# A change to a kernel

A Trainium2 kernel in Tile. Each change is traced through the code before it is run; then its result is given, and at the end why.

## The inputs

From the reference program:

~~~python
D_MODEL = 1024
BATCH = 1
SEQ = 1024
DEPTH = 1
HEAD_DIM = 64
FOX_HEADS = 8
FOX_WIDTH = FOX_HEADS * HEAD_DIM
DIFF_HEADS = 4
DIFF_QK_DIM = 64
DIFF_V_DIM = 2 * DIFF_QK_DIM
DIFF_WIDTH = DIFF_HEADS * DIFF_V_DIM
MIX_WIDTH = FOX_WIDTH + DIFF_WIDTH
D_FF = ((8 * D_MODEL + 767) // 768) * 256
BLOCK_Q = 128
EPS = 1e-6
NEG_INF = -1e30
SPLIT_SIZES = (
    FOX_WIDTH,
    FOX_WIDTH,
    FOX_WIDTH,
    FOX_HEADS,
    2 * DIFF_HEADS * DIFF_QK_DIM,
    2 * DIFF_HEADS * DIFF_QK_DIM,
    DIFF_WIDTH,
)
IN_WIDTH = sum(SPLIT_SIZES)
MIX_WIDTH_2 = D_MODEL
POOL_WIDTH = MIX_WIDTH_2 // 2
POOL_WINDOWS = (2, 4, 8, 16)
N_POOL_GROUPS = len(POOL_WINDOWS)
POOL_GROUP = POOL_WIDTH // N_POOL_GROUPS
NA_WIDTH = MIX_WIDTH_2 - POOL_WIDTH
NA_HEAD_DIM = 64
NA_HEADS = NA_WIDTH // NA_HEAD_DIM
GRID_W = 64
WIN_ROWS = 8
WIN_COLS = 16
COL_BLOCK = 16
COL_BAND = 2 * WIN_COLS
N_COL_BLOCKS = GRID_W // COL_BLOCK
D_FF_2 = 4 * D_MODEL
IN_WIDTH_2 = POOL_WIDTH + 3 * NA_WIDTH
def setup_inputs(seed=0):
    out = dict(first_inputs(seed))
    for name, value in second_inputs(seed + 1).items():
        if name != "x":
            out[name + "_2"] = value
    return out
def setup_inputs(seed=0):
    import zlib
    import numpy as np
    out = dict(_drawn_inputs(seed))
    spreads = {}
    factors = {'lambda_k1': 3.017,
     'lambda_q2': 3.182,
     'diff_norm_g': 4.685,
     'ffn_norm_g': 4.048,
     'norm_mix_g_2': 4.786,
     'norm_mlp_g_2': 3.349,
     'final_g_2': 2.875}
    for name, (base, spread) in spreads.items():
        noise = np.random.default_rng([zlib.crc32(name.encode()), seed]).standard_normal(out[name].shape)
        drawn = base * np.exp(spread * noise) if base else spread * noise
        out[name] = __import__('jax').numpy.asarray(drawn.astype(out[name].dtype))
    for name, factor in factors.items():
        out[name] = (out[name] * factor).astype(out[name].dtype)
    return out
~~~

## The kernel

This version passes the check below. Parts that the changes do not touch are left out, as marked.

~~~python
from contextlib import ExitStack
import numpy as np
import concourse.bass as bass
import concourse.tile as tile
from concourse import mybir
from concourse.masks import make_identity
from concourse._compat import with_exitstack
F32 = mybir.dt.float32
F32R = mybir.dt.float32r
AF = mybir.ActivationFunctionType
ALU = mybir.AluOpType
PSUM = bass.MemoryType.PSUM
DRAM = bass.MemoryType.DRAM
P = 128
NT = 8
NK = 8
S = 1024
EPS = 1e-6
NEG = -1e30
LAM_INIT = 0.2
BIG = 3.0e38
def f32(ap):
    return ap.bitcast(F32)
class Weights:
    def __init__(self, k, raw_pool, depth):
        self.k, self.raw_pool, self.depth = k, raw_pool, depth
        self.todo, self.loaded = [], []
        self.pool_low = False
    def add(self, aps):
        self.todo += aps
    def prefetch(self, depth=None):
        while self.todo and len(self.loaded) < (depth or self.depth):
            ap = self.todo.pop(0)
            n = ap.shape[-1]
            raw = self.raw_pool.tile([P, 2112], F32, tag="raw", name="raw")
            self.k.nc.sync.dma_start(raw[:, :n], ap)
            self.loaded.append((raw, n))
    def ring(self, *pools):
        self.slots = [p for p, n in pools for _ in range(n)]
    def get(self):
        self.prefetch(1)
        raw, n = self.loaded.pop(0)
        out, m = [], n // 2
        for k in range(2):
            pool = self.slots.pop(0)
            self.slots.append(pool)
            h = pool.tile([P, max(m, 1024)], F32R, tag="wh", name="wh")
            l = pool.tile([P, max(m, 1024)], F32R, tag="wl", name="wl")
            self.k.split(h[:, :m], l[:, :m], raw[:, k * m:(k + 1) * m], self.pool_low)
            out.append((h[:, :m], l[:, :m]))
        self.prefetch()
        return out
class Kern:
    def __init__(self, tc, ctx, a):
        self.tc, self.nc, self.a = tc, tc.nc, a
        nc = self.nc
        self.const = ctx.enter_context(tc.tile_pool(name="const", bufs=1))
        self.raw = ctx.enter_context(tc.tile_pool(name="rawp", bufs=2))
        self.sm = ctx.enter_context(tc.tile_pool(name="small", bufs=8))
        self.ps = ctx.enter_context(tc.tile_pool(name="ps", bufs=4, space=PSUM))
        self.dram = ctx.enter_context(tc.tile_pool(name="scr", bufs=1, space=DRAM))
        self.ident = self.const.tile([P, P], F32, name="ident")
        make_identity(nc, self.ident)
        self.mhalf = self.const.tile([P, 1], F32, name="mhalf")
        nc.vector.memset(self.mhalf, -0.5)
        self.w = Weights(self, self.raw, 2)
    def one(self):
        return self.ps.tile([P, 512], F32, tag="one", name="one", bufs=8)
    def stat(self, n=1):
        return self.sm.tile([P, n], F32, tag=f"st{n}", name="st")
    def split(self, h, l, src, pool=False):
        self.nc.scalar.activation(h, src, AF.Copy)
        (self.nc.gpsimd if pool else self.nc.vector).tensor_tensor(l, src, f32(h), ALU.subtract)
    def rstd(self, ss, width):
        v = self.stat()
        self.nc.vector.tensor_scalar(v, ss, 1.0 / width, EPS, ALU.mult, ALU.add)
        r = self.stat()
        self.nc.gpsimd.tensor_tensor(r, v, self.mhalf, ALU.pow)
        return r
    def rms(self, y, x, g, out=None, width=1024):
        ss = self.stat()
        self.nc.scalar.activation(y, x, AF.Square, accum_out=ss)
        r = self.rstd(ss, width)
        self.nc.vector.scalar_tensor_tensor(y if out is None else out, x, r, g, ALU.mult, ALU.mult)
    def gain(self, pool, i, name):
        g = pool.tile([P, 1024], F32, tag=name, name=name, bufs=1)
        self.nc.sync.dma_start(g, self.a["gains"][i:i + 1, :].partition_broadcast(P))
        return g
    def to_act(self, y, t):
        nc = self.nc
        actH, actL = self.act
        for b in range(2):
            ps = self.one()
            for j in range(4):
                k = 4 * b + j
                nc.tensor.transpose(ps[:, j * P:(j + 1) * P], y[:, k * P:(k + 1) * P], self.ident)
            v = ps.rearrange("p (k t) -> p k t", t=P)
            self.split(actH[:, 4 * b:4 * b + 4, t * P:(t + 1) * P],
                       actL[:, 4 * b:4 * b + 4, t * P:(t + 1) * P], v)
    def act_tiles(self, pool):
        aH = pool.tile([P, NK, S], F32R, name="actH")
        aL = pool.tile([P, NK, S], F32R, name="actL")
        self.act = (aH, aL)
        return aH, aL
    def proj_T(self, ps, w, cols, half, part=None):
        aH, aL = self.act
        n = 0
        for j in range(2):
            wH, wL = (y.rearrange("p (k c) -> p k c", k=4) for y in w[j])
            for w_, ac in ((wH, aH), (wH, aL), (wL, aH)):
                for k in range(4):
                    if part is None or n // 8 == part:
                        self.nc.tensor.matmul(ps, lhsT=w_[:, k, cols:cols + P],
                                              rhs=ac[:, 4 * j + k, half * 512:half * 512 + 512],
                                              start=(n == 0), stop=(n == 23))
                    n += 1
    def proj_tok(self, ps, w, t):
        aH, aL = self.act
        n = 0
        for j in range(2):
            wH, wL = (y.rearrange("p (k c) -> p k c", k=4) for y in w[j])
            for w_, ac in ((wH, aH), (wL, aH), (wH, aL)):
                for k in range(4):
                    self.nc.tensor.matmul(ps, lhsT=ac[:, 4 * j + k, t * P:(t + 1) * P], rhs=w_[:, k, :],
                                          start=(n == 0), stop=(n == 23))
                    n += 1
    def down(self, x, ops, t):
        nc = self.nc
        dst = [self.one(), self.one()]
        n, last = 0, 12 * len(ops) - 2
        for aH, aL, w in ops:
            for kk in range(2):
                wH, wL = w[kk]
                for a_, w_ in ((aH, wH), (aH, wL), (aL, wH)):
                    for h in range(2):
                        nc.tensor.matmul(dst[h], lhsT=a_[:, kk, t * P:(t + 1) * P],
                                         rhs=w_[:, h * 512:(h + 1) * 512],
                                         start=(n < 2), stop=(n >= last))
                        n += 1
        for h, p_ in enumerate(dst):
            xs = x[:, t, h * 512:(h + 1) * 512]
            nc.vector.tensor_tensor(xs, p_, xs, ALU.add)
    @staticmethod
    def weave(main, fill, reserve=0.0, lead=0.0):
        pt, ft = sum(m[1] for m in main) - lead, sum(c for _, c in fill) - reserve
        fill, pd, fd, nf = list(fill), -lead, 0.0, 0
        def one():
            nonlocal fd, nf
            g, c = fill.pop(0)
            g()
            fd += c
            nf += 1
        for f, c, *need in main:
            while need and nf < need[0]:
                one()
            f()
            pd += c
            while fill and fd / ft < pd / pt and fd < ft:
                one()
        while fill:
            one()
    def qk(self, qh, ql, khl, nk):
        out = []
        for c in range(0, nk, 512):
            w = min(512, nk - c)
            ps = self.one()[:, :w]
            self.nc.tensor.matmul(ps, lhsT=qh, rhs=khl[:, c:c + w], start=True, stop=False)
            self.nc.tensor.matmul(ps, lhsT=ql, rhs=khl[:, c:c + w], start=False, stop=True)
            out.append(ps)
        return out
    def softmax_exp(self, banks, bias, e):
# ... lines 172 to 184 left out
    def load_qk(self, pool, qd, kd, hd, bufs):
        nc = self.nc
        qh = pool.tile([P, S], F32R, tag="qh", name="qh", bufs=bufs)
        ql = pool.tile([P, S], F32R, tag="ql", name="ql", bufs=bufs)
        khl = pool.tile([P, S], F32R, tag="khl", name="khl", bufs=bufs)
        e = slice(hd * 64, (hd + 1) * 64)
        for j in range(2):
            h = slice(j * 64, (j + 1) * 64)
            nc.sync.dma_start(f32(khl)[h], kd[j, e])
            nc.sync.dma_start(f32(qh)[h], qd[0, e])
            nc.sync.dma_start(f32(ql)[h], qd[1, e])
        return qh, ql, khl
    def load_v(self, pool, vd, c0, n):
        nc = self.nc
        out = []
        kts = 1024 // n
        for j in range(NT // kts):
            v = pool.tile([P, 1024], F32R, tag="v", name="v", bufs=4)
            v = v.rearrange("p (t c) -> p t c", c=n)
            nc.sync.dma_start(f32(v), vd[:, j * kts:(j + 1) * kts, c0:c0 + n])
            out += [v[:, k, :] for k in range(kts)]
        return out
    def transposes(self, pool, pair, g):
        nc = self.nc
        out = []
        for m in range(g + 1):
            ps = self.one()
            n = 0
            for kt in (2 * m, 2 * m + 1):
                for q in range(2):
                    if kt > 2 * g + q:
                        continue
                    nc.tensor.transpose(ps[:, n * P:(n + 1) * P], pair[q][:, kt * P:(kt + 1) * P], self.ident)
                    n += 1
            ph = pool.tile([P, 512], F32R, tag="pth", name="pth", bufs=4)
            pl = pool.tile([P, 512], F32R, tag="ptl", name="ptl", bufs=4)
            self.split(ph[:, :n * P], pl[:, :n * P], ps[:, :n * P])
            out.append((ph, pl))
        return out
    def head_out(self, pool, dst, ps, odd, n, view=None):
        nc = self.nc
        lo, hi = (64, 0) if odd else (0, 64)
        tmp = pool.tile([P, n], F32, tag="htmp", name="htmp", bufs=1)
        nc.scalar.activation(tmp[lo:lo + 64, :], ps[hi:hi + 64, :n], AF.Copy)
        a, b = ps[lo:lo + 64, :n], tmp[lo:lo + 64, :]
        if view:
            a, b = view(a), view(b)
        nc.vector.tensor_tensor(dst, a, b, ALU.add)
    def evac_qk(self, pool, ps, scale):
        nc = self.nc
        h = pool.tile([P, 512], F32R, tag="sh", name="sh")
        l = pool.tile([P, 512], F32R, tag="sl", name="sl")
        nc.scalar.activation(h, ps, AF.Copy, scale=scale)
        nc.vector.scalar_tensor_tensor(l, ps, scale, f32(h), ALU.mult, ALU.subtract)
        return h, l
    def norm_load(self, pool, gi):
        nc = self.nc
        xt, ys = [None] * NT, [None] * NT
        def load(t):
            xt[t] = pool.tile([P, S], F32, tag="e", name="xt", bufs=6)
            nc.sync.dma_start(xt[t], self.a["x"][t * P:(t + 1) * P, :])
        load(0)
        g = pool.tile([P, S], F32, tag="bias", name="gmix")
        nc.sync.dma_start(g, self.a["gains"][gi:gi + 1, :].partition_broadcast(P))
        load(1)
        self.w.prefetch(1)
        def norm(t):
            if t + 2 < NT:
                load(t + 2)
            ys[t] = pool.tile([P, S], F32, tag="b", name="y")
            self.rms(ys[t], xt[t], g)
        return norm, lambda t: self.to_act(ys[t], t)
    def block1_mix(self, enter_x):
        nc, tc, a = self.nc, self.tc, self.a
        mxd = [self.dram.tile([P, S], F32, name=f"mx{i}") for i in range(8)]
        vd = [self.dram.tile([P, NT, 512], F32, name=f"vd{i}") for i in range(4)]
        qd = [self.dram.tile([2, P, S], F32, name=f"q{i}") for i in range(8)]
        kd = [self.dram.tile([2, P, S], F32, name=f"k{i}") for i in range(8)]
        cd = self.dram.tile([8, S], F32, name="cd")
        pieces = [a["wv0"], a["wv"][0], a["wqk"][0], a["wqk"][1]]
        pieces += [{"v": lambda i: a["wv"][i - 1], "f": lambda i: a["wqk"][i], "d": lambda i: a["wqk"][4 + i]}[k](i)
                   for k, i in self.FILL]
        self.w.add(pieces)
        at_ctx = tc.tile_pool(name="att", bufs=2)
        at = at_ctx.__enter__()
        cT = at.tile([P, NT, 8], F32, name="cT", bufs=1)
        lam = at.tile([P, 1], F32, name="lam", bufs=1)
        tri = at.tile([P, P], F32, name="tri", bufs=1)
        gd = at.tile([P, P], F32, name="gd", bufs=1)
        at2_ctx = tc.tile_pool(name="att2", bufs=2)
        with tc.tile_pool(name="act", bufs=1, side="right") as apool, \
                tc.tile_pool(name="w1", bufs=2, side="right") as wp, \
                tc.tile_pool(name="stage", bufs=2, side="right") as st:
            self.act_tiles(apool)
            with tc.tile_pool(name="w1b", bufs=2, side="right") as wpb:
                self.w.ring((wp, 2), (wpb, 2))
                norm, trans = self.norm_load(at, 0)
                w = self.w.get()
                for t in range(NT):
                    norm(t)
                lf = at.tile([P, NT, 8], F32, name="lf", bufs=1)
                for t in range(NT + 2):
                    if t < NT:
                        trans(t)
                    if t == 4:
                        w1 = self.w.get()
                    if t >= 2:
                        self.proj_v(st, w, vd, 0, t - 2, lf)
                nc.sync.dma_start(tri, a["tri"])
                nc.sync.dma_start(gd, a["gd"][0:1, :].partition_broadcast(P))
                nc.vector.tensor_scalar(gd, gd, 1.0 - LAM_INIT, None, ALU.mult)
                self.lambda_(at, lam)
                for t in range(NT):
                    self.proj_v(st, w1, vd, 1, t, lf)
                    if t == 1:
                        finish = self.forget(at, lf, cT, cd)
                    if t == 3:
                        w = self.w.get()
                for n in range(2):
                    for f, _ in self.proj_qk(st, qd, kd, n, w):
                        f()
                    w = None
                    if n == 0:
                        w = self.w.get()
                        finish()
            at2 = at2_ctx.__enter__()
            self.w.ring((wp, 2))
            fill, done = [], {("f", 0): 0, ("f", 1): 0}
            for kind, i in self.FILL:
                if kind == "v":
                    fill += self.proj_v_all(st, vd, i)
                else:
                    fill += self.proj_qk(st, qd, kd, i if kind == "f" else 4 + i)
                done[kind, i] = len(fill)
            fox = lambda i: self.fox_pair(at, at2, i, qd[i], kd[i], vd, cd, cT, tri, mxd[i], done["f", i])
            diff = lambda h: self.diff_head(at, at2, h, qd[4 + h], kd[4 + h], vd, gd, lam, mxd[4 + h], done["d", h])
            units = fox(0) + fox(1) + diff(0) + fox(2) + diff(1) + fox(3) + diff(2) + diff(3)
            steps = self.pipeline(units)
            cut = next(n for n, m in enumerate(steps) if m[2:] and m[2] == len(fill))
            self.weave(steps[:cut], fill)
        x = enter_x()
        steps = [m[:2] for m in steps[cut:]]
        self.weave(steps, self.w_out_early(x, mxd, (0, 1, 2), self.ops), 20.0, 6.0)
        at2_ctx.__exit__(None, None, None)
        at_ctx.__exit__(None, None, None)
        return x, mxd
    FILL = (("v", 2), ("d", 0), ("f", 2), ("d", 1), ("f", 3), ("v", 3), ("d", 2), ("d", 3))
    def proj_v(self, st, w, vd, pc, t, lf=None):
        nc = self.nc
        width = 264 if pc == 0 else 256
        ps = self.one()
        self.proj_tok(ps[:, :width], w, t)
        vt = st.tile([P, 512], F32R, tag="sh", name="vt")
        if pc < 2:
            v4 = vt.rearrange("p (u s e) -> p u s e", u=2, s=4)
            s4 = ps[:, :256].rearrange("p (u s e) -> p u s e", u=2, s=2)
            self.split(v4[:, :, 0:4:3, :], v4[:, :, 1:3, :], s4)
        else:
            v4 = vt.rearrange("p (u s e) -> p u s e", u=2, s=2)
            s4 = ps[:, :256].rearrange("p (u e) -> p u e", u=2)
            self.split(v4[:, :, 0, :], v4[:, :, 1, :], s4)
        nc.sync.dma_start(vd[pc][:, t, :], f32(vt))
        if pc == 0:
            nc.vector.tensor_copy(lf[:, t, :], ps[:, 256:264])
    def proj_v_all(self, st, vd, pc):
        w = []
        def f(t):
            if t == 0:
                w.append(self.w.get())
            self.proj_v(st, w[0], vd, pc, t)
        return [(lambda t=t: f(t), 2.6) for t in range(NT)]
    def proj_qk(self, st, qd, kd, i, w=None):
        nc = self.nc
        state = {"w": w}
        def f(qi, half, part):
            if state["w"] is None:
                state["w"] = self.w.get()
            if part == 0:
                state["ps"] = self.one()
            ps = state["ps"]
            self.proj_T(ps, state["w"], qi * P, half, part)
            if part == 2:
                hl = self.evac_qk(st, ps, 0.125 if qi == 0 else 1.0)
                for x in range(2):
                    nc.sync.dma_start((qd, kd)[qi][i][x, :, half * 512:(half + 1) * 512], f32(hl[x]))
        return [(lambda q=q, h=h, p=p: f(q, h, p), 1.73) for q in range(2) for h in range(2) for p in range(3)]
    def lambda_(self, vp, lam):
        nc, a = self.nc, self.a
        lv_ = vp.tile([P, 256], F32, tag="htmp", name="lv", bufs=1)
        lv = lv_.rearrange("p (a b) -> p a b", a=4)
        nc.sync.dma_start(lv_, a["lams"][0:1, :].partition_broadcast(P))
        prod = vp.tile([P, 64], F32, tag="dt1", name="lprod", bufs=1)
        e = []
        for j in range(2):
# ... lines 379 to 382 left out
            nc.scalar.activation(ex, acc, AF.Exp)
            e.append(ex)
        nc.vector.tensor_tensor(lam, e[0], e[1], ALU.subtract)
        nc.vector.tensor_scalar(lam, lam, LAM_INIT, None, ALU.add)
    def forget(self, at, lfT, cT, cd):
        nc, a = self.nc, self.a
        mk = lambda nm: at.tile([8, S], F32, tag="e", name=nm, bufs=6)
        lf = mk("lf")
        for t in range(0, NT, 4):
            pf = self.one()
            for k in range(4):
                nc.tensor.transpose(pf[:8, k * P:(k + 1) * P], lfT[:, t + k, :], self.ident)
            nc.vector.tensor_copy(lf[:, t * P:(t + 4) * P], pf[:8, :])
        b = at.tile([8, 1], F32, tag="bf", name="bf", bufs=1)
        nc.sync.dma_start(b, a["b_forget"])
        z, u, t1, t2, t3 = mk("z"), mk("u"), mk("t1"), mk("t2"), mk("t3")
        nc.vector.tensor_scalar(z, lf, b, None, ALU.add)
        nc.scalar.activation(u, z, AF.Abs)
        nc.scalar.activation(u, u, AF.Exp, scale=-1.0)
# ... lines 402 to 414 left out
        def finish():
            ps = self.one()
            for t in range(NT):
                nc.tensor.transpose(ps[:, t * 8:t * 8 + 8], u[:, t * P:(t + 1) * P], self.ident[:8, :8])
            nc.vector.tensor_copy(cT.rearrange("p t h -> p (t h)"), ps[:, :64])
        return finish
    GROUPS = (3, 0, 2, 1)
    @staticmethod
    def pipeline(units):
        out = []
        n = len(units)
        get = lambda k, j: units[k][j] if 0 <= k < n and len(units[k]) > j else []
        for k in range(-2, n + 4):
            out += get(k + 2, 4)
            s1, s2, s3, s4 = get(k, 0), get(k - 2, 1), get(k - 3, 2), get(k - 4, 3)
            m = max(1, len(s1) // max(1, len(s3)))
            for j in range(max(len(s1), m * len(s3))):
                out += s1[j:j + 1]
                if j % m == 0:
                    out += s3[j // m:j // m + 1]
            out += s2 + s4
        return out
    def fox_pair(self, at, at2, i, qd, kd, vd, cd, cT, tri, mxd, need):
        nc = self.nc
        units = []
        st = {}
        def load(hd):
            h = 2 * i + hd
            nc_row = at.tile([P, S], F32, tag="bias", name="negc")
            nc.sync.dma_start(nc_row, cd[h:h + 1, :].partition_broadcast(P))
            st[hd] = self.load_qk(at2, qd, kd, hd, 3) + (self.load_v(at2, vd[i // 2], (h % 4) * P, P), nc_row)
        def scores(u, hd, g, q):
            if u["first"] and hd == 0 and q == 0:
                st["mix"] = at2.tile([P, S], F32, tag="mix", name="mix", bufs=1)
# ... lines 449 to 453 left out
            b = at.tile([P, S], F32, tag="b", name="b")
# ... lines 455 to 457 left out
            e = at.tile([P, S], F32, tag="e", name="e", bufs=6)
            r = self.softmax_exp(ps, b[:, :nk], e[:, :nk])
            nc.gpsimd.tensor_scalar(e[:, :nk], e[:, :nk], r, 1.0, ALU.mult, ALU.mult)
            u["e"].append(e)
        def values(u, hd, g):
            v = st[hd][3]
            o = self.one()
            for kt in range(2 * g + 2):
                full = kt < 2 * g + 1
                off = (kt % 2) * 256
                for x in range(2):
                    p_ = u["pts"][kt // 2][x]
                    last = kt == 2 * g + 1 and x == 1
                    nc.tensor.matmul(o[:, :256] if full else o[:, 128:256], lhsT=v[kt],
                                     rhs=p_[:, off:off + (256 if full else 128)],
                                     start=(kt == 0 and x == 0), stop=last)
            self.head_out(at, st["mix"][hd * 64:(hd + 1) * 64, g * 256:(g + 1) * 256], o, hd == 1, 256)
            if hd == 1 and g == self.GROUPS[-1]:
                nc.sync.dma_start(mxd, st["mix"])
        for hd in range(2):
            for g in self.GROUPS:
                u = {"e": [], "first": g == self.GROUPS[0]}
                def trans(u=u, g=g):
                    u["pts"] = self.transposes(at2, u["e"], g)
                qc = lambda q: 0.12 * (2 * g + q + 1)
                units.append(([(lambda u=u, hd=hd, g=g, q=q: scores(u, hd, g, q), qc(q)) for q in range(2)],
                              [(trans, 0.11 * (4 * g + 3))],
                              [(lambda u=u, hd=hd, g=g: values(u, hd, g), 0.22 * (2 * g + 2))],
                              [], [(lambda hd=hd: load(hd), 0.0, need)] if u["first"] else []))
        return units
    def diff_head(self, at, at2, h, qd, kd, vd, gd, lam, mxd, need):
        nc = self.nc
        units = []
        st = {}
        def load():
            st["al"] = at.tile([P, S], F32, tag="bias", name="alibi")
            nc.sync.dma_start(st["al"], self.a["alibi"][:, h, :])
            st["qk"] = [self.load_qk(at2, qd, kd, c, 3) for c in range(2)]
            st["v"] = self.load_v(at2, vd[2 + h // 2], (h % 2) * 256, 256)
        def scores(u, g, q, c):
            if u["first"] and q == 0 and c == 0:
                st["mix"] = at2.tile([P, S], F32, tag="mix", name="mix", bufs=1)
# ... lines 500 to 504 left out
            if c == 0:
                e = at.tile([P, S], F32, tag="e", name="e", bufs=6)
            else:
                e = at.tile([P, S], F32, tag="b", name="e1")
            r = self.softmax_exp(ps, st["al"][:, S - nk:], e[:, :nk])
            if c == 0:
                u["e"].append(e)
                u["r"] = r
            else:
# ... lines 514 to 517 left out
        def values(u, g, q):
            qt = 2 * g + q
            o = self.one()
            for kt in range(qt + 1):
# ... lines 522 to 524 left out
                for x in range(2):
                    nc.tensor.matmul(o[:, :256], lhsT=u["pts"][kt // 2][x][:, n * P:(n + 1) * P], rhs=st["v"][kt],
                                     start=(kt == 0 and x == 0), stop=(kt == qt and x == 1))
            t1 = at.tile([P, P], F32, tag="dt1", name="dt1", bufs=1)
            t2 = at.tile([P, P], F32, tag="dt2", name="dt2", bufs=4)
# ... lines 530 to 534 left out
            nc.vector.scalar_tensor_tensor(t2, t1, r, gd, ALU.mult, ALU.mult)
            u["o"].append(t2)
        def turn(u, g):
            tp = self.one()
            for q in range(2):
                nc.tensor.transpose(tp[:, q * P:(q + 1) * P], u["o"][q], self.ident)
            nc.scalar.activation(st["mix"][:, 2 * g * P:(2 * g + 2) * P], tp[:, :256], AF.Copy)
            if g == self.GROUPS[-1]:
                nc.sync.dma_start(mxd, st["mix"])
        for g in self.GROUPS:
            u = {"e": [], "o": [], "first": g == self.GROUPS[0]}
            def trans(u=u, g=g):
                u["pts"] = self.transposes(at2, u["e"], g)
            units.append(([(lambda u=u, g=g, q=q, c=c: scores(u, g, q, c), 0.12 * (2 * g + q + 1))
                           for q in range(2) for c in range(2)],
                          [(trans, 0.11 * (4 * g + 3))],
                          [(lambda u=u, g=g, q=q: values(u, g, q), 0.22 * (2 * g + q + 1)) for q in range(2)],
                          [(lambda u=u, g=g: turn(u, g), 0.22)],
                          [(load, 0.0, need)] if u["first"] else []))
        return units
    def mix_load(self, mxd, c, pool=False):
        m = self.raw.tile([P, 2112], F32, tag="raw", name="mixin")
        m = m[:, :2048].rearrange("p (k t) -> p k t", k=2)
        for kk in range(2):
            self.nc.sync.dma_start(m[:, kk, :], mxd[2 * c + kk])
        mh, ml = self.ahal()
        self.split(mh, ml, m, pool)
        return mh, ml
    def mix_ops(self, mxd, c):
        return self.mix_load(mxd, c) + (self.w.get(),)
    def w_out(self, x, mxd, cs):
        ops = {}
        def f(c, t):
            if t == 0:
                ops[c] = self.mix_ops(mxd, c)
            self.down(x, [ops[c]], t)
        return [(lambda c=c, t=t: f(c, t), 2.6) for c in cs for t in range(NT)]
    def w_out_early(self, x, mxd, cs, ops):
        def f(c, t):
            if c == cs[0] and t == 0:
                for k in cs[:2]:
                    ops[k] = self.mix_load(mxd, k, True)
            if t == 0:
                ops[c] += (self.w.get(),)
            if t == 4 and c + 1 not in ops:
                ops[c + 1] = self.mix_load(mxd, c + 1, True)
            self.down(x, [ops[c]], t)
        return [(lambda c=c, t=t: f(c, t), 2.6) for c in cs for t in range(NT)]
    def ahal(self):
        return (self.ap.tile([P, 2, S], F32R, tag="ah", name="ah"),
                self.ap.tile([P, 2, S], F32R, tag="al", name="al"))
    def down_norm(self, pool, x, ops, gains, names, lag=3, final=None):
        gs = [self.gain(pool, i, n) for i, n in zip(gains, names)]
        ys = []
        def trans(t):
            if final is None:
                self.to_act(ys[t], t)
        for t in range(NT):
            self.down(x, ops, t)
            if len(gs) > 1:
                y = pool.tile([P, S], F32, tag="y", name="y")
                self.rms(y, x[:, t, :], gs[0], out=x[:, t, :])
            y = pool.tile([P, S], F32, tag="y", name="y")
            self.rms(y, x[:, t, :], gs[-1])
            ys.append(y)
            if final is not None:
                self.nc.sync.dma_start(final[t * P:(t + 1) * P, :], y)
            if t >= lag:
                trans(t - lag)
        return [lambda t=t: trans(t) for t in range(NT - lag, NT)]
    def ffn(self, x, n_f, gated, tail):
        nc, tc = self.nc, self.tc
        with tc.tile_pool(name="tf", bufs=2) as tp:
            pend = None
            nch = n_f // 2
            for c in range(nch):
                ah, al = self.ahal()
                ws = [self.w.get()]
                if gated:
                    ws.append(self.w.get())
                order = [(kk, half) for kk in range(2) for half in range(2)]
                if c == 0:
                    order = [(0, 0), (1, 0), (0, 1), (1, 1)]
                for n, (kk, half) in enumerate(order):
                    sl = slice(half * 512, half * 512 + 512)
                    f = tp.tile([P, 512], F32, tag="f", name="f")
                    m = tp.tile([P, 512], F32, tag="m", name="m")
# ... lines 622 to 632 left out
                    self.split(ah[:, kk, sl], al[:, kk, sl], m)
                    if c == 0 and n < 2:
                        for g in tail[n * 2:n * 2 + 2]:
                            g()
                if c == nch - 1:
                    return [pend + (self.w.get(),), (ah, al, self.w.get())]
                if pend:
                    op = pend + (self.w.get(),)
                    for t in range(NT):
                        self.down(x, [op], t)
                pend = (ah, al)
    def block2_mix(self, x, mxd, tail, st, w_out_start):
        nc, tc, a = self.nc, self.tc, self.a
        vnd = self.dram.tile([4, 64, 4, 1024], F32, name="vn")
        qd = [self.dram.tile([2, P, S], F32, name=f"nq{i}") for i in range(4)]
        kd = [self.dram.tile([2, P, S], F32, name=f"nk{i}") for i in range(4)]
        with tc.tile_pool(name="na", bufs=2, side="right") as at:
            for pc in range(2):
                w = self.w.get()
                for t in range(NT):
                    if pc == 0 and t >= NT - len(tail):
                        tail[t - (NT - len(tail))]()
                    ps = self.one()
                    self.proj_tok(ps[:, :256], w, t)
                    vt = st.tile([P, 512], F32R, tag="sh", name="vt")
                    v4 = vt.rearrange("p (u s e) -> p u s e", u=2, s=4)
                    s4 = ps[:, :256].rearrange("p (u s e) -> p u s e", u=2, s=2)
                    self.split(v4[:, :, 0:4:3, :], v4[:, :, 1:3, :], s4)
                    for r in range(2):
                        nc.sync.dma_start(vnd[t // 2, :, (t % 2) * 2 + r, pc * 512:(pc + 1) * 512],
                                          f32(vt)[r * 64:(r + 1) * 64])
            for i in range(2):
                for f, _ in self.na_proj(at, st, qd, kd, i):
                    f()
            units, fill = [], []
            for i in range(4):
                units += self.na_pair(at, i, qd[i], kd[i], vnd, mxd[4 + i])
            for i in (2, 3):
                fill += self.na_proj(at, st, qd, kd, i)
            more, last = self.pool_mix(at, st, mxd)
            fill += more
            first = []
            def w_out(t):
                if t == 0:
                    first.append(w_out_start())
                self.down(x, first, t)
            fill += [(lambda t=t: w_out(t), 2.6) for t in range(NT)]
            fill.insert(len(fill) - 3, last)
            self.weave(self.pipeline(units), fill, 3.0)
    def na_proj(self, at, st, qd, kd, i):
        nc = self.nc
        state = {"w": None}
        def f(qi, half, part):
            if state["w"] is None:
                state["w"] = self.w.get()
            if part == 0:
                state["ps"] = self.one()
            ps = state["ps"]
            self.proj_T(ps, state["w"], qi * P, half, part)
            if part < 2:
                return
            h = st.tile([P, 512], F32R, tag="sh", name="sh")
            l = st.tile([P, 512], F32R, tag="sl", name="sl")
            f = at.tile([P, 512], F32, tag="ws", name="sf", bufs=1)
            if qi == 0:
                fv = f.rearrange("p (j r c) -> p r j c", j=4, r=8)
                pv = ps.rearrange("p (r j c) -> p r j c", r=8, j=4)
                nc.scalar.activation(fv, pv, AF.Copy, scale=0.125)
            else:
                fv = f.rearrange("p (g c r) -> p g r c", g=2, r=4)
                pv = ps.rearrange("p (g r c) -> p g r c", g=2, r=4)
                nc.scalar.activation(fv, pv, AF.Copy)
            self.split(h, l, f)
            for x, sx in ((0, h), (1, l)):
                d, src = (qd, kd)[qi][i][x], f32(sx)
                if qi == 0:
                    d = d.rearrange("e (j f c) -> e j f c", j=4, f=2)[:, :, half, :]
                    src = src.rearrange("e (j c) -> e j c", j=4)
                else:
                    d = d[:, half * 512:(half + 1) * 512]
                nc.sync.dma_start(d, src)
        return [(lambda q=q, h=h, p=p: f(q, h, p), 1.73) for q in range(2) for h in range(2) for p in range(3)]
    def na_pair(self, at, i, qd, kd, vnd, mxd):
        nc = self.nc
        units = []
        st = {}
        def load(hd):
            if hd == 0:
                st["mix"] = at.tile([P, S], F32, tag="mix", name="mix", bufs=2)
            st[hd] = self.load_qk(at, qd, kd, hd, 2)
        def scores(u, hd, j):
            if j == 0:
                load(hd)
            h = 2 * i + hd
            qh, ql, khl = st[hd]
            kv = khl.rearrange("p (g c r) -> p g c r", g=4, c=64)
            b0 = (0, 8, 24, 32)[j]
            bias = at.tile([P, 2, 384], F32, tag="nbias", name="nbias")
            nc.sync.dma_start(bias.rearrange("p a b -> p (a b)"), self.a["nab"][h, j])
            u["v"] = at.tile([P, 4, P], F32R, tag="nv", name="nv", bufs=3)
            nc.sync.dma_start(f32(u["v"]), vnd[:, b0:b0 + 32, :, h * P:(h + 1) * P].rearrange("g c r e -> (c r) g e"))
            e = u["e"] = at.tile([P, 2, 384], F32, tag="ne", name="ne", bufs=3)
            for hf in range(2):
                sl = slice(j * 256 + hf * P, j * 256 + hf * P + P)
                mv = kv[:, hf:hf + 3, b0:b0 + 32, :].rearrange("p g c r -> p g (c r)")
                dst = self.one()[:, :384]
                nc.tensor.matmul(dst, lhsT=qh[:, sl], rhs=mv, start=True, stop=False)
                nc.tensor.matmul(dst, lhsT=ql[:, sl], rhs=mv, start=False, stop=True)
                r = self.softmax_exp([dst], bias[:, hf, :], e[:, hf, :])
                nc.gpsimd.tensor_scalar(e[:, hf, :], e[:, hf, :], r, 1.0, ALU.mult, ALU.mult)
        def trans(u):
            u["pts"] = []
            for blocks in (((0, 1), (1, 0), (0, 2), (1, 1)), ((0, 0), (1, 2))):
                tp = self.one()
                n = len(blocks) * P
                for m, (hf, kb) in enumerate(blocks):
                    nc.tensor.transpose(tp[:, m * P:(m + 1) * P], u["e"][:, hf, kb * P:(kb + 1) * P], self.ident)
                ph = at.tile([P, n], F32R, tag=f"nph{n}", name="nph", bufs=n // 256)
                pl = at.tile([P, n], F32R, tag=f"npl{n}", name="npl", bufs=n // 256)
                self.split(ph, pl, tp[:, :n])
                u["pts"].append((ph, pl))
        def values(u, hd, j):
            o = self.one()
            plan = [(1, 0, 0, 256, 0), (2, 0, 256, 256, 0), (0, 1, 0, 128, 0), (3, 1, 128, 128, 128)]
            for m, (g, s, off, n, col) in enumerate(plan):
                for x in range(2):
                    nc.tensor.matmul(o[:, col:col + n], lhsT=u["v"][:, g, :], rhs=u["pts"][s][x][:, off:off + n],
                                     start=(m == 0 and x == 0), stop=(m == 3 and x == 1))
            mix = st["mix"]
            dst = mix[hd * 64:(hd + 1) * 64].rearrange("p (r jj c) -> p r jj c", jj=4, c=16)[:, :, j, :]
            self.head_out(at, dst, o, hd == 1, 256, view=lambda t: t.rearrange("p (r c) -> p r c", c=16))
            if hd == 1 and j == 3:
                nc.sync.dma_start(mxd, mix)
        for hd in range(2):
            for j in range(4):
                u = {}
                units.append(([(lambda u=u, hd=hd, j=j: scores(u, hd, j), 0.65)],
                              [(lambda u=u: trans(u), 0.65)],
                              [(lambda u=u, hd=hd, j=j: values(u, hd, j), 0.87)]))
        return units
    def pool_mix(self, at, st, mxd):
        nc, a = self.nc, self.a
        wf = at.tile([P, 512], F32, tag="ws", name="wpf", bufs=1)
        nc.sync.dma_start(wf, a["wpool"])
        wh = at.tile([P, 512], F32R, name="wph", bufs=1)
        wl = at.tile([P, 512], F32R, name="wpl", bufs=1)
        self.split(wh, wl, wf)
        psc = at.tile([P, 4], F32, name="psc", bufs=1)
        nc.sync.dma_start(psc, a["pscale"])
        rc = at.tile([P, 64], F32, name="rc", bufs=1)
        nc.sync.dma_start(rc, a["rcount"].partition_broadcast(P))
        state = {}
        def proj(g, half, part):
            if g % 2 == 0 and half == 0 and part == 0:
                state["w"] = self.w.get()
            if half == 0 and part == 0:
                u = state["u"] = at.tile([P, 1040], F32, tag="u", name="u", bufs=1)
# ... lines 790 to 800 left out
            s = at.tile([P, 1040], F32, tag="ws", name="ws", bufs=1)
# ... lines 802 to 809 left out
            edge = at.tile([P, 16], F32, tag="edge", name="edge")
# ... lines 811 to 820 left out
            for half in range(2):
                mh = st.tile([P, 512], F32R, tag="sh", name="pmh")
                ml = st.tile([P, 512], F32R, tag="sl", name="pml")
                self.split(mh, ml, um[:, half * 512:half * 512 + 512])
                state["hl"].append((mh, ml))
        def mixg(g):
            mix = at.tile([P, S], F32, tag="mix", name="mix", bufs=2)
            for half in range(2):
                sl = slice(half * 512, half * 512 + 512)
                mh, ml = state["hl"][half]
                ps = self.one()
                for n, (w_, m2) in enumerate(((wh, mh), (wh, ml), (wl, mh))):
                    nc.tensor.matmul(ps, lhsT=w_[:, g * P:(g + 1) * P], rhs=m2, start=(n == 0), stop=(n == 2))
                nc.scalar.activation(mix[:, sl], ps, AF.Copy, scale=psc[:, g:g + 1])
            nc.sync.dma_start(mxd[g], mix)
        out = []
        for g in range(4):
            steps = [(lambda g=g, h=h, p=p: proj(g, h, p), 1.73) for h in range(2) for p in range(3)]
            if g:
                steps.insert(5, (lambda g=g: mixg(g - 1), 1.3))
            out += steps
        return out, (lambda: mixg(3), 1.3)
    def run(self, out):
        nc, tc, a = self.nc, self.tc, self.a
        ex = ExitStack()
        ex.enter_context(tc.manual_schedule(engines={mybir.EngineType.PE}))
        def enter_x():
            xp = ex.enter_context(tc.tile_pool(name="xres", bufs=1, side="right"))
            wH = ex.enter_context(tc.tile_pool(name="wH", bufs=3, side="right"))
            self.app = tc.tile_pool(name="ahal", bufs=2, side="right")
            self.ap = self.app.__enter__()
            self.w.ring((wH, 3))
            self.wH, self.w.pool_low = wH, True
            x = xp.tile([P, NT, S], F32, name="x")
            for t in range(NT):
                nc.sync.dma_start(x[:, t, :], a["x"][t * P:(t + 1) * P, :])
            self.w.add([a["wo"][i] for i in range(4)])
            self.w.depth, self.ops = 1, {}
            return x
        x, mxd = self.block1_mix(enter_x)
        gu, dn = [a["wgu"][i] for i in range(22)], [a["wdn"][i] for i in range(11)]
        wl = gu[:2]
# ... lines 863 to 865 left out
        st2 = ex.enter_context(tc.tile_pool(name="st2", bufs=2))
        wH = self.wH
        actp = tc.tile_pool(name="act2", bufs=1)
        self.act_tiles(actp.__enter__())
        with tc.tile_pool(name="nf", bufs=3) as npool:
            ops = [self.ops[3] + (self.w.get(),)]
            self.w.depth, self.w.pool_low = 2, False
            with tc.tile_pool(name="wX", bufs=1) as wX:
                self.w.ring((wH, 3), (wX, 1))
                tail = self.down_norm(npool, x, ops, [1], ["gffn"])
                ops = self.ffn(x, 22, True, tail)
                self.w.add([a["w2"][i] for i in range(8)])
                tail = self.down_norm(npool, x, ops, [2, 3], ["gfin", "gmix2"])
        self.app.__exit__(None, None, None)
        self.w.ring((wH, 3))
        mxd2 = [self.dram.tile([P, S], F32, name=f"my{i}") for i in range(8)]
        def w_out_start():
            actp.__exit__(None, None, None)
            self.ap = ex.enter_context(tc.tile_pool(name="ahal2", bufs=2))
            wX2 = ex.enter_context(tc.tile_pool(name="wX2", bufs=1))
            self.w.ring((wH, 3), (wX2, 1))
            self.w.add([a["wo2"][i] for i in range(4)])
            up, dn = [a["wup2"][i] for i in range(16)], [a["wdn2"][i] for i in range(16)]
            wl = up[:1]
            for c in range(15):
                wl += up[c + 1:c + 2] + [dn[c]]
            self.w.add(wl + [dn[15]])
            return self.mix_ops(mxd2, 0)
        self.block2_mix(x, mxd2, tail, st2, w_out_start)
        self.act_tiles(ex.enter_context(tc.tile_pool(name="act3", bufs=1, side="right")))
        with tc.tile_pool(name="nf2", bufs=3) as npool:
            for f, _ in self.w_out(x, mxd2, (1, 2)):
                f()
            ops = [self.mix_ops(mxd2, 3)]
            tail = self.down_norm(npool, x, ops, [4], ["gmlp"])
            ops = self.ffn(x, 32, False, tail)
            self.down_norm(npool, x, ops, [5], ["gfinal"], final=out)
        ex.close()
@with_exitstack
def body(ctx: ExitStack, tc: tile.TileContext, out, a):
    Kern(tc, ctx, a).run(out)
def _pieces(w, cols):
    w = w[:, cols]
    return w.reshape(8, P, w.shape[1]).transpose(1, 0, 2).reshape(P, -1)
def _down(w):
    n = w.shape[0] // 256
    return w.reshape(n, 2, P, w.shape[1]).transpose(0, 2, 1, 3).reshape(n, P, -1)
# ... lines 913 to 931 left out
def _layouts(i):
    A = {k: np.asarray(v) for k, v in i.items()}
# ... lines 934 to 946 left out
    o["gd"] = A["diff_norm_g"].reshape(1, 128)
    o["wo"] = _down(A["w_out"][0])
    g, u = A["w_gate"][0], A["w_up"][0]
    gu = np.concatenate([g.reshape(1024, 22, 1, 128), u.reshape(1024, 22, 1, 128)], axis=2).reshape(1024, -1)
# ... lines 951 to 967 left out
    t = ar(S)
    cnt = lambda k: np.clip(t - k // 2 + k, 0, S) - np.clip(t - k // 2, 0, S)
    rc = [np.float32(1) / cnt(k).astype(np.float32) for k in (2, 4, 8, 16)]
    o["rcount"] = np.concatenate([np.concatenate([r[:8], r[-8:]]) for r in rc])
    return {k: np.ascontiguousarray(v, dtype=np.float32) for k, v in o.items()}
def kernel(**inputs):
    import concourse.bacc as _bacc
    import concourse.tile as _tile
    from concourse.bass_utils import run_bass_kernel_spmd as _run
    nc = _bacc.Bacc("TRN2", target_bir_lowering=False, num_devices=1, dynamic_dma_scratch_size=1024)
    arrays, args = {}, {}
    for name, a in _layouts(inputs).items():
        arrays[f"in_{name}_dram"] = a
        args[name] = nc.dram_tensor(f"in_{name}_dram", a.shape, mybir.dt.from_np(a.dtype), kind="ExternalInput").ap()
    out = nc.dram_tensor("out_0_dram", (S, 1024), F32, kind="ExternalOutput").ap()
# ... lines 983 to 987 left out
~~~

## The check

Each version is built for the chip and then run in the instruction-level simulator with its race detector on. The run must end, and the outputs must be finite and agree with the reference within bounds. A version can fail by a data race, a semaphore race, a deadlock, NaN or inf, wrong values, a read of memory that it has not written, or a refusal by the build. The simulator fills memory that was never written with NaN and refuses most reads of bytes that still belong to an earlier tile. Tile gives a tile its slot at its first write; tiles of one tag take their slots in the order in which the code first writes them, while other ready work may be reordered; a deadlock over slots is found when the kernel is built.

## Change 1, to the kernel above

~~~diff
--- before.py
+++ after.py
@@ -19,6 +19,11 @@
 NEG = -1e30
 LAM_INIT = 0.2
 BIG = 3.0e38
+LAG = 2
+LEAD1 = 10.0
+LEAD2 = 12.0
+RES2 = 6.0
+WAIT3 = 10.0
 def f32(ap):
     return ap.bitcast(F32)
 class Weights:
@@ -247,10 +252,11 @@
         g = pool.tile([P, S], F32, tag="bias", name="gmix")
         nc.sync.dma_start(g, self.a["gains"][gi:gi + 1, :].partition_broadcast(P))
         load(1)
+        load(2)
         self.w.prefetch(1)
         def norm(t):
-            if t + 2 < NT:
-                load(t + 2)
+            if t + 3 < NT:
+                load(t + 3)
             ys[t] = pool.tile([P, S], F32, tag="b", name="y")
             self.rms(ys[t], xt[t], g)
         return norm, lambda t: self.to_act(ys[t], t)
@@ -278,18 +284,22 @@
             self.act_tiles(apool)
             with tc.tile_pool(name="w1b", bufs=2, side="right") as wpb:
                 self.w.ring((wp, 2), (wpb, 2))
+                self.w.depth, self.w.pool_low = 1, True
                 norm, trans = self.norm_load(at, 0)
-                w = self.w.get()
                 for t in range(NT):
                     norm(t)
+                    if t == 1:
+                        w = self.w.get()
+                self.w.depth = 2
                 lf = at.tile([P, NT, 8], F32, name="lf", bufs=1)
-                for t in range(NT + 2):
+                for t in range(NT + LAG):
                     if t < NT:
                         trans(t)
-                    if t == 4:
+                    if t == 5:
                         w1 = self.w.get()
-                    if t >= 2:
-                        self.proj_v(st, w, vd, 0, t - 2, lf)
+                        self.w.pool_low = False
+                    if t >= LAG:
+                        self.proj_v(st, w, vd, 0, t - LAG, lf)
                 nc.sync.dma_start(tri, a["tri"])
                 nc.sync.dma_start(gd, a["gd"][0:1, :].partition_broadcast(P))
                 nc.vector.tensor_scalar(gd, gd, 1.0 - LAM_INIT, None, ALU.mult)
@@ -321,10 +331,11 @@
             units = fox(0) + fox(1) + diff(0) + fox(2) + diff(1) + fox(3) + diff(2) + diff(3)
             steps = self.pipeline(units)
             cut = next(n for n, m in enumerate(steps) if m[2:] and m[2] == len(fill))
-            self.weave(steps[:cut], fill)
+            self.weave(steps[:cut], fill, 0.0, -LEAD1)
         x = enter_x()
         steps = [m[:2] for m in steps[cut:]]
-        self.weave(steps, self.w_out_early(x, mxd, (0, 1, 2), self.ops), 20.0, 6.0)
+        self.weave(steps, self.w_out_early(x, mxd, (0, 1, 2), self.ops), RES2, LEAD2)
+        self.ops[3] = self.mix_load(mxd, 3)
         at2_ctx.__exit__(None, None, None)
         at_ctx.__exit__(None, None, None)
         return x, mxd
@@ -573,10 +584,10 @@
         def f(c, t):
             if c == cs[0] and t == 0:
                 for k in cs[:2]:
-                    ops[k] = self.mix_load(mxd, k, True)
+                    ops[k] = self.mix_load(mxd, k)
             if t == 0:
                 ops[c] += (self.w.get(),)
-            if t == 4 and c + 1 not in ops:
+            if t == 4 and c + 1 not in ops and c != cs[-1]:
                 ops[c + 1] = self.mix_load(mxd, c + 1, True)
             self.down(x, [ops[c]], t)
         return [(lambda c=c, t=t: f(c, t), 2.6) for c in cs for t in range(NT)]
@@ -672,11 +683,8 @@
             more, last = self.pool_mix(at, st, mxd)
             fill += more
             first = []
-            def w_out(t):
-                if t == 0:
-                    first.append(w_out_start())
-                self.down(x, first, t)
-            fill += [(lambda t=t: w_out(t), 2.6) for t in range(NT)]
+            fill += [(lambda: first.append(w_out_start()), WAIT3)]
+            fill += [(lambda t=t: self.down(x, first, t), 2.6) for t in range(NT)]
             fill.insert(len(fill) - 3, last)
             self.weave(self.pipeline(units), fill, 3.0)
     def na_proj(self, at, st, qd, kd, i):
~~~

### Trace

1. The diff in order, without judgement.
   - New constants: LAG=2, LEAD1=10, LEAD2=12, RES2=6, WAIT3=10.
   - `norm_load`: a third `load` up front, then `load(t + 3)`; tag "e", six slots.
   - `block1_mix`: weight depth 1 and `pool_low` True at first, first `get` after `norm(1)`, depth 2 afterwards, second `get` at t == 5 followed by `pool_low = False`; tags "raw", "wh", "wl".
   - First weave: lead −10. Second weave: reserve 6, lead 12.
   - `self.ops[3] = self.mix_load(mxd, 3)` after the second weave; `w_out_early` no longer loads it, and loads 0 and 1 with the VectorE subtract.
   - `block2_mix`: `w_out_start` becomes its own fill entry of cost 10.

2. x loads. Can the deeper prefetch overrun "e" or skip a tile? Before the loop: xt 0, 1, 2. `norm(0)` loads 3, `norm(3)` loads 6, `norm(4)` loads 7, and `norm(5)` to `norm(7)` load none, so all eight exist. The seventh tile, xt[6], needs the slot of xt[0], last read in `norm(0)`; xt[7] needs xt[1], last read in `norm(1)`. Both releases come from earlier code, so neither load waits on itself.

3. y tiles. Tag "b" has the pool's two slots, and all norms are written before `trans(0)`. Does `norm(2)` block everything? It waits for `trans(0)`, whose transposes are first on the manually ordered PE and need only ys[0] and the identity. Only PE is held in code order by `manual_schedule(engines={mybir.EngineType.PE})`. The moved `get` depends on no y tile, and the first `proj_v` follows `trans(2)`, which needs y2, free after `trans(0)`. The chain advances.

4. Weights under depth 1. `norm_load` prefetches wv0 (n = 2112, exactly the raw width). The `get` after `norm(1)` pops it, splits halves of 1056 columns into wp's two slots, and `prefetch()` loads wv[0] into the second raw slot. Depth becomes 2. At t == 5 wv[0] is popped into wpb's two fresh slots, then wqk[0] and wqk[1] go into the raw slots whose split readers are already in the code. `w` exists before `proj_v(..., 0, ...)` at t = 2, and `w1` before its loop. With LAG=2, t runs 0..9 and t − LAG runs 0..7, all tokens.
   Is the GpSimd subtract legal? Operands are raw, h and l, all SBUF; the Trainium skill's PSUM page bars GpSimd only from PSUM. `to_act` still calls `split` with pool False, so its PSUM source stays on VectorE. Legal.

5. First weave. `pt = sum - lead` becomes sum + 10 and `pd = -lead` starts at 10, so fill runs earlier. After the first main step about 10/158 of the roughly 166 fill cost is issued: about 10.5, some five `proj_v` steps of 2.6. Could a consumer precede its producer? Each fox or diff load still carries `need`, and `while need and nf < need[0]` forces its fill first; vd[2] and vd[3] stand before d0 and d2 in FILL. Earlier fill only helps.
   Does an open `state["ps"]` starve PSUM? It spans three fill parts. The steady rate is one 1.73 part per about 1.65 main cost, while the main tiles finish through readers that do not depend on the later part. Seven of eight slots remain for them, so the open one is not what they wait for.
   `cut` does not depend on the lead, and the final `while fill` empties the list.

6. Second weave: does any mix load now precede its DRAM write? Units: fox0 0–7, fox1 8–15, diff0 16–19, fox2 20–27, diff1 28–31, fox3 32–39, diff2 40–43, diff3 44–47. The load of unit 44 is issued at k = 42, the cut.
   - mx3 is written by values of unit 39 at k = 42, just after the first score, with main cost near 1.5. Fill starts only once pd exceeds 0, that is after 12 of main cost. So `ops[1]`, reading mx2 and mx3, follows.
   - mx4 and mx5: diff1's last turn, unit 31, is at k = 35, before the cut; `ops[2]` is loaded at c = 1, t = 4.
   - mx6 and mx7: turns of units 43 and 47 at k = 47 and 51.

7. Suspicion: with the reserve cut from 20 to 6, does the load of `ops[3]` read mx7 too early? Fill costs 62.4; ft = 56.4; main after the cut is about 39.4 and pt about 27.4. Step c = 2, t = 4 has 52 of cost before it, below 56.4, so it can now be issued inside the main list, ahead of turn 47. That would be a fault if the old line remained. The added `c != cs[-1]` stops it: cs[-1] is 2. The load moved after `self.weave(...)`, which returns only when every main step is issued. Closed by that pair.
   `self.ops` is the dict set in `enter_x` and passed as `ops`, so `self.ops[3] + (self.w.get(),)` in `run` finds a two-tuple.

8. Slots for that load. raw order: m0, m1, wo0, wo1, wo2, m2, wo3, m3. m3 takes a slot freed by the split of m2 or wo2, both earlier in the code; wo3 stays for `run`. "ah"/"al" have two slots: op 3 takes op 1's, whose last `down` is c = 1, t = 7, earlier in PE order. No cycle. The subtract for ops 0, 1 and 3 on VectorE reads two SBUF tensors both starting at partition 0, so the skill's different-quadrant hazard does not arise.

9. `block2_mix`. The new entry is a (callable, cost) pair, as `g, c = fill.pop(0)` expects, and fills `first` before any `down(x, first, t)`. `fill.insert(len(fill) - 3, last)` still lands between downs 4 and 5.
   Does `actp.__exit__` come early? All `proj_T` users, the na projections and pool `proj` up to g = 3, stand earlier in `fill`, so act is last read by earlier PE work. `mix_ops(mxd2, 0)` reads my0 and my1, written by `mixg(0)` and `mixg(1)`, inserted in groups 1 and 2, earlier. Eight w2 pieces are taken by then (2 v, 4 qk, 2 pool), so the next `get` is wo2[0].

10. Do pairs 2 and 3, which carry no `need`, still find qd and kd? Fill ft is about 116 against main 69.4, where it was about 106. Pair 2 starts its scores with at least 14 units behind, about 30 of main, so about 50 of fill, and its projection needs 20.8; pair 3 needs 41.5 by about 47 of main, near 79 of fill. The margin grows.
    The "mix" tag, two slots: one na mix is held, pool mixes are written and sent out at once, so the other slot keeps turning over. `mixg(3)`'s "sh"/"sl" halves have no later writer in the fill.

11. Forecast. No new pool or tile size appears, and the partly omitted bodies are not changed. The riskiest new access is the read of mx6 and mx7 for `ops[3]`; its placement after the weave, with `c != cs[-1]`, puts it behind both writes. The change is expected to pass.

Verdict before the run: it passes the check (chance of passing: 87 in 100).

### Result

The version passed the check.

## Why change 1 passed

A near version produced NaN or inf:

~~~text
NonfiniteError: mx7_85 has 131072 nan elements, 100%
~~~

From that version to this one:

~~~diff
--- before.py
+++ after.py
@@ -336,4 +336,5 @@
         steps = [m[:2] for m in steps[cut:]]
         self.weave(steps, self.w_out_early(x, mxd, (0, 1, 2), self.ops), RES2, LEAD2)
+        self.ops[3] = self.mix_load(mxd, 3)
         at2_ctx.__exit__(None, None, None)
         at_ctx.__exit__(None, None, None)
@@ -587,5 +588,5 @@
             if t == 0:
                 ops[c] += (self.w.get(),)
-            if t == 4 and c + 1 not in ops:
+            if t == 4 and c + 1 not in ops and c != cs[-1]:
                 ops[c + 1] = self.mix_load(mxd, c + 1, True)
             self.down(x, [ops[c]], t)
~~~

The easiest place to break is the read of mx7 for `ops[3]`. `RES2` is 6.0 where the old reserve was 20.0, so ft is 62.4 − 6 = 56.4, and pt is 39.36 − 12 = 27.36. Fill step c = 2, t = 4 has 52.0 ahead of it. It is released when pd passes about 25.2, near 37.2 of main, before diff 3's last `turn`, which issues `nc.sync.dma_start(mxd, st["mix"])`. With 20.0 held back, ft was 42.4, so that step came only after every main step.

The near version has the new reserve but neither `c != cs[-1]` nor the load after the weave. There the step at t == 4 would trace `mix_load(mxd, 3, True)` ahead of the only write of mx7. Tile orders accesses as the code issues them, so the read stays first and meets unwritten DRAM. The message fits: 131072 is 128 × 1024, the whole of mx7. mx6 is already written by then, and the message does not name it.

The rule comes from the code's issue order together with the simulator's NaN fill. In this version the guard skips that load, and `self.ops[3] = self.mix_load(mxd, 3)` follows `self.weave(...)`, which returns after all main steps.

On a chip. No chip run of this version is shown, and a pass in the simulator leaves that open.

The trace in hindsight. The forecast was right. Step 7 decided it: its 62.4, 56.4, 39.4, 27.4 and 52 all recount, and it foresaw the near version's fault by asking what happens "if the old line remained". Step 6's order also recounts: unit 47's turn falls at k = 51. The pass settles, for the simulator, the slot doubts of steps 2, 3 and 8 and the projection margins of step 10. Step 9's claim about the last reads of act leans on the partly omitted pool `proj`, and step 5's PSUM argument on partly omitted score bodies; the run agrees with both.

To carry over. When a change alters the reserve or lead of a cost-driven interleave, recompute where each fill step that reads scratch DRAM is issued relative to the main step that writes it, since Tile keeps a read that is issued first ahead of the write.
